# A change to a kernel

A Trainium2 kernel in Tile. Each change is traced through the code before it is run; then its result is given, and at the end why.

## The inputs

From the reference program:

~~~python
D_MODEL = 1024
BATCH = 1
SEQ = 256
DEPTH = 1
GLA_HEADS = 4
GLA_DK = 64
GLA_DV = 128
GLA_LOWRANK = 16
GLA_TAU = 16.0
GLA_CHUNK = 64
MOBA_HEADS = 8
MOBA_DH = 64
MOBA_BLOCK = 256
MOBA_TOPK = 3
MOBA_QCHUNK = 128
REL_BUCKETS = 32
REL_MAX_DIST = 128
MEM_LEN = 256
MEM_HEADS = 4
MEM_DH = 128
N_GROUPS = 4
EXPERTS_PER_GROUP = 8
N_EXPERTS = N_GROUPS * EXPERTS_PER_GROUP
TOPK_IN_GROUP = 2
D_EXPERT = 512
MOE_BLOCK = 128
EPS = 1e-6
GLA_QK = GLA_HEADS * GLA_DK
GLA_V = GLA_HEADS * GLA_DV
MOBA_W = MOBA_HEADS * MOBA_DH
MEM_W = MEM_HEADS * MEM_DH
IN_SPLITS = (GLA_QK, GLA_QK, GLA_V, GLA_V, GLA_LOWRANK, MOBA_W, MOBA_W, MOBA_W, D_MODEL, D_MODEL)
D_IN = sum(IN_SPLITS)
SPLIT_POINTS = tuple(sum(IN_SPLITS[:i + 1]) for i in range(len(IN_SPLITS) - 1))
DEPTH_2 = 2
DIFF_HEADS = 4
DIFF_HEAD_DIM = 64
DIFF_WIDTH = DIFF_HEADS * 2 * DIFF_HEAD_DIM
SB_HEADS = 8
SB_HEAD_DIM = 64
SB_WIDTH = SB_HEADS * SB_HEAD_DIM
IN_COLS = 3 * DIFF_WIDTH + 3 * SB_WIDTH + 2 * D_MODEL
def setup_inputs(seed=0):
    out = dict(first_inputs(seed))
    for name, value in second_inputs(seed + 1).items():
        if name != "x":
            out[name + "_2"] = value
    return out
def setup_inputs(seed=0):
    import zlib
    import numpy as np
    out = dict(_drawn_inputs(seed))
    spreads = {}
    factors = {'g_mem': 4.167,
     'g_cross': 3.888,
     'b_gate_2': 8.0,
     'diff_subln_2': 4.814,
     'norm_ffn_2': 3.074,
     'norm_final_2': 8.043,
     'g_moe': 3.242,
     'b_router_group': 8.0,
     'b_router_expert': 3.523}
    for name, (base, spread) in spreads.items():
        noise = np.random.default_rng([zlib.crc32(name.encode()), seed]).standard_normal(out[name].shape)
        drawn = base * np.exp(spread * noise) if base else spread * noise
        out[name] = __import__('jax').numpy.asarray(drawn.astype(out[name].dtype))
    for name, factor in factors.items():
        out[name] = (out[name] * factor).astype(out[name].dtype)
    return out
~~~

## The kernel

This version passes the check below. Parts that the changes do not touch are left out, as marked.

~~~python
import collections
import functools
import itertools
import math
from contextlib import ExitStack
import numpy as np
import concourse.bass as bass
import concourse.tile as tile
from concourse import mybir
from concourse._compat import with_exitstack
F32 = mybir.dt.float32
F32R = mybir.dt.float32r
# ... lines 13 to 16 left out
P = 128
T = 256
NT = T // P
D = 1024
KD = D // P
KC = 2
RAW = 4
MOE_RAW = 16
LAG = 3
PAST = 16
OVER = 9
GAINS = 8
SECOND = 7
SHARES = 8
WARM = 3
# ... lines 32 to 37 stand in the diff
BUCKET_FROM = [16, 19, 21, 24, 27, 31, 35, 40, 46, 52, 59, 67, 77, 87, 99, 113]
def _bucket(d):
    return d if d < 16 else 16 + sum(d >= b for b in BUCKET_FROM) - 1
def make_consts():
    i = np.arange(P)
    s, c = i[:, None], i[None, :]
    f = np.float32
    cols = {}
    cols["ident"] = (s == c).astype(f)
    cols["tri16"] = ((s <= c) & (s // 64 == c // 64)).astype(f) / f(16.0)
    cols["nlincl"] = -(s >= c).astype(f)
    cols["nones"] = -np.ones((P, P), f)
# ... lines 50 to 59 left out
    cols["order"] = np.broadcast_to(np.arange(32, dtype=f), (P, 32))
# ... lines 61 to 74 left out
    where, at = {}, 0
# ... lines 76 to 80 left out
GROUPS = (("ident", "ones", "before", "comb", "slots", "index", "down_from", "order"), ("tri16", "bucket"),
          ("cos", "sin", "cneg", "kltq", "nlincl", "nones"))
CONSTS, WHERE = make_consts()
@with_exitstack
def forward(ctx: ExitStack, tc: tile.TileContext, a: dict, out: bass.AP, dbg=None, upto=99):
    nc = tc.nc
    mm = nc.tensor.matmul
    const = ctx.enter_context(tc.tile_pool(name="const", bufs=1))
    big = ctx.enter_context(tc.tile_pool(name="big", bufs=1))
# ... lines 90 to 93 left out
    gbp = ctx.enter_context(tc.tile_pool(name="gbp", bufs=1))
    sml = ctx.enter_context(tc.tile_pool(name="sml", bufs=3))
    psm = ctx.enter_context(tc.tile_pool(name="psm", bufs=4, space=bass.MemoryType.PSUM))
    pst = ctx.enter_context(tc.tile_pool(name="pst", bufs=2, space=bass.MemoryType.PSUM))
    psa = ctx.enter_context(tc.tile_pool(name="psa", bufs=2, space=bass.MemoryType.PSUM))
    dram = ctx.enter_context(tc.tile_pool(name="dram", bufs=1, space=bass.MemoryType.DRAM))
    def new(pool, shape, dt=F32, name="t", **kw):
        return pool.tile(shape, dt, name=name, tag=name, **kw)
    def bcast_rows(ap, n=P):
        return bass.AP(tensor=ap.tensor, offset=ap.offset, ap=[[0, n]] + [list(x) for x in ap.ap])
    x = new(big, [P, NT, D], name="x")
# ... lines 105 to 115 left out
    ident = cst("ident")
    mhalf = new(const, [P, 8], name="mhalf")
    nc.vector.memset(mhalf, -0.5)
    def rstd_of(ss, n, dim, name):
        v = new(sml, [P, 8], name="v_" + name)
        nc.vector.tensor_scalar(v[:, :n], ss, 1.0 / dim, EPS, op0=ALU.mult, op1=ALU.add)
# ... lines 122 to 124 left out
    def gain(ap, pool=gbp, eng=nc.sync):
        g = new(pool, [P, D], name="gain")
        eng.dma_start(out=g, in_=bcast_rows(ap))
        return g
    def split(pool, shape, name):
        return new(pool, shape, F32R, name=name + "h"), new(pool, shape, F32R, name=name + "l")
    def free(ins):
        return ins
    def pe_only(ins):
        return keep(ins)
    def transpose_split(src, hi, lo, t, nk, scale=None, order=free):
# ... lines 136 to 142 stand in the diff
            order(nc.vector.tensor_sub(l, ps[:, :nk], h.bitcast(F32)))
        else:
            nc.scalar.activation(h, ps[:, :nk], AF.Copy, scale=scale)
            nc.vector.scalar_tensor_tensor(l, ps[:, :nk], scale, h.bitcast(F32), op0=ALU.mult, op1=ALU.subtract)
    def new_h(pool=big, pre="h"):
        return [split(pool, [P, 4, T], pre + n) for n in "AB"]
    def slices(*halves):
        return [(h[0][:, k], h[1][:, k]) for h in halves for k in range(h[0].shape[1])]
    class Norm:
        def __init__(self, g, pool=big, pre="h"):
            self.g, self.h = g, new_h(pool, pre)
            self.ss = new(sml, [P, 2, NT], name="ss" + pre)
        def feed(self, src, t, half, lag=0):
            hs = slice(half * 512, half * 512 + 512)
            xg = new(tmp, [P, 512], name="xg")
            nc.vector.tensor_mul(xg, src, self.g[:, hs])
            if lag:
                soon(lag, lambda: transpose_split(xg, *self.h[half], t, 4, order=pe_only))
            else:
                transpose_split(xg, *self.h[half], t, 4)
            sq = new(tmp, [P, 512], name="sq", bufs=1)
            nc.scalar.activation(sq, src, AF.Square, accum_out=self.ss[:, half, t:t + 1])
        def feed_later(self, *v):
            self.feed(*v, lag=FEED)
        def done(self):
            s2 = new(sml, [P, NT], name="s2")
            nc.vector.tensor_add(s2, self.ss[:, 0], self.ss[:, 1])
            self.r = rstd_of(s2, NT, D, "n")
            self.xs = slices(*self.h)
            return self
        def scale(self, t):
            return self.r[:, t:t + 1]
    def norm_rows(src, g, out):
        ss = new(sml, [P, 1], name="ss")
        nc.scalar.activation(out, src, AF.Square, accum_out=ss)
        r = rstd_of(ss, 1, D, "n")
        nc.vector.scalar_tensor_tensor(out, src, r[:, 0:1], g, op0=ALU.mult, op1=ALU.mult)
    def scaled(dst, src, r, eng):
        if eng == "s":
            nc.scalar.activation(dst, src, AF.Copy, scale=r)
        else:
            nc.vector.tensor_scalar(dst, src, r, None, op0=ALU.mult)
    def keep(ins):
        return tc.keep_in_program_order(ins)
# ... lines 187 to 189 left out
    def load(parts, kc, n, pool=wraw, tag="raw"):
        raw = chunk(pool, tag, kc, n)
        at = 0
        for src in parts:
            w = src.shape[1]
            nc.sync.dma_start(out=raw[:, :kc, at:at + w], in_=src.rearrange("(k p) n -> p k n", p=P))
            at += w
        return raw
    def high(raw, kc, n, order=free):
        h = chunk(whi, "wh", kc, n, F32R)
        order(nc.scalar.activation(h[:, :kc], raw[:, :kc], AF.Copy))
        return h
    def low(raw, h, kc, n, order=free, eng=nc.vector):
        l = chunk(wlo, "wl", kc, n, F32R)
        order(eng.tensor_sub(l[:, :kc], raw[:, :kc], h[:, :kc].bitcast(F32)))
        return l
    def halves(raw, kc, n, *order):
        h = high(raw, kc, n, *order)
# ... lines 208 to 221 stand in the diff
        step = KC if n == 512 else nk
        chunks = [(k0, min(step, nk - k0)) for k0 in range(0, nk, step)]
        def go(t, k0, kc, wh, wl):
            for i, (part, ww) in enumerate(((0, wh), (1, wh), (0, wl))):
                for k in range(kc):
                    order(mm(ps[t][:, :n], xs[k0 + k][part][:, t * P:(t + 1) * P], ww[:, k, :n],
                             start=(k0 == 0 and i == 0 and k == 0), stop=(k0 + kc == nk and i == 2 and k == kc - 1)))
                    passed()
        held = []
        for c, (k0, kc) in enumerate(chunks):
            ww = wload([p[k0 * P:(k0 + kc) * P, :] for p in parts], kc, n)
            if c < len(chunks) - tail:
                for t in range(NT):
                    go(t, k0, kc, *ww)
            else:
                held.append((k0, kc, *ww))
        if loaded:
            loaded()
        for t in range(NT):
            for c in held:
                go(t, *c)
            evac(t, ps[t])
    def add_to_x(xs, W, then=None, loaded=None, order=free):
        for half in range(2):
            hs = slice(half * 512, (half + 1) * 512)
            def evac(t, ps):
                nc.vector.tensor_add(x[:, t, hs], x[:, t, hs], ps)
                if then:
                    then(x[:, t, hs], t, half)
            dense(xs, [W[:, hs]], 512, evac, 3 if half else 1, loaded if half else None, order)
    def dump(name, ap):
        if dbg is not None and name in dbg:
            nc.sync.dma_start(out=dbg[name], in_=ap)
    gmix = gain(a["g_mix"][0], eng=nc.gpsimd)
    nc.scalar.preload_act_table_set("natural_log_exp_and_others")
    n1 = Norm(gmix)
    for t in range(NT):
        for half in range(2):
            n1.feed(x[:, t, half * 512:half * 512 + 512], t, half)
    n1.done()
    w_in = a["w_in"][0]
    mix = ExitStack()
    mp = mix.enter_context(tc.tile_pool(name="mixp", bufs=1))
# ... lines 265 to 270 left out
    pt = new(psa, [P, 512], name="at")
    for i, (part, ww) in enumerate(((0, wah), (1, wah), (0, wa_l))):
        for k in range(KD):
            mm(pt[:, 0:T], ww[:, k], n1.xs[k][part], start=(i == 0 and k == 0), stop=(i == 2 and k == KD - 1))
    alT = new(mp, [16, T], name="alT")
    nc.vector.tensor_copy(alT, pt[0:16, 0:T])
    pl = new(psa, [P, NT, 256], name="at")
    la = new(mp, [P, NT, 256], name="la")
    for t in range(NT):
        mm(pl[:, t], alT[:, t * P:(t + 1) * P], wal, start=True, stop=True)
        nc.vector.scalar_tensor_tensor(la[:, t], pl[:, t], n1.scale(t), bal, op0=ALU.mult, op1=ALU.add)
    az = new(mp, [P, 512], name="th", bufs=2).rearrange("p (t n) -> p t n", t=NT)
    nc.scalar.activation(az, la, AF.Abs)
    nc.scalar.activation(az, az, AF.Exp, scale=-1.0)
    nc.scalar.activation(az, az, AF.Ln, bias=1.0)
    nc.vector.scalar_tensor_tensor(la, la, 0.0, az, op0=ALU.min, op1=ALU.subtract)
    pbt = new(psa, [P, 2, T], name="at")
# ... lines 288 to 291 left out
    nc.scalar.activation(bT, pbt.rearrange("p j (n c) -> p (j n) c", c=64), AF.Copy)
# ... lines 293 to 297 left out
    nc.scalar.activation(eqp, d1, AF.Exp)
    nc.scalar.activation(d1, d1, AF.Exp, scale=-1.0)
    nc.scalar.activation(d2, d2, AF.Exp, scale=-1.0)
    nc.scalar.activation(bT, bT, AF.Exp)
# ... lines 302 to 304 left out
    def evac(t, pp):
        qk = new(tmp, [P, 512], name="rows")
        scaled(qk, pp, n1.scale(t), "s")
        ps = new(pst, [P, 4, P], name="tp")
        for k in range(4):
            nc.tensor.transpose(ps[:, k, :], qk[:, k * P:(k + 1) * P], ident)
        ts = slice(t * P, (t + 1) * P)
        nc.vector.scalar_tensor_tensor(qe[:, :, ts], ps[:, 0:2], 0.125, qe[:, :, ts], op0=ALU.mult, op1=ALU.mult)
        nc.vector.tensor_mul(ke[:, :, ts], ke[:, :, ts], ps[:, 2:4])
        nc.vector.scalar_tensor_tensor(qi[:, :, ts], ps[:, 0:2], 0.125, qi[:, :, ts], op0=ALU.mult, op1=ALU.mult)
        nc.vector.tensor_mul(kd[:, :, ts], kd[:, :, ts], ps[:, 2:4])
    dense(n1.xs, [w_in[:, 0:512]], 512, evac)
# ... lines 317 to 321 left out
    pb = new(psa, [P, 512], name="at")
    mm(pb[0:8, 0:384], rbaug, cst("bucket")[0:33], start=True, stop=True)
    brow = new(tmp, [P, 512], name="rows")[0:8, 0:384]
# ... lines 325 to 329 left out
    bias = new(mp, [P, 8, 384], name="bias")
    for off, cols in ((127, slice(0, 256)), (255, slice(256, 384))):
        skew = bass.AP(tensor=rdram.tensor, offset=rdram.offset + off,
                       ap=[[8 * 384 - 1, P], [384, 8], [1, cols.stop - cols.start]])
        nc.gpsimd.dma_start(out=bias[:, :, cols], in_=skew)
# ... lines 335 to 337 left out
    pk = new(pst, [P, NT, 2, P], name="tp")
    for t in range(NT):
        for j in range(2):
            nc.tensor.transpose(pk[:, t, j], kd[:, j, t * P:(t + 1) * P], ident)
    nc.scalar.activation(kds, pk, AF.Copy)
    attm = new(mp, [P, 2, 2, NT, P], name="attm")
    nc.gpsimd.memset(attm, 0.0)
    for hh in range(2):
        ps = new(psa, [P, 2, NT, P], name="at")
        for j in range(2):
            for t in range(NT):
                ts = slice(t * P, (t + 1) * P)
# ... lines 350 to 354 left out
    def rows_into(dst, nrm):
        return lambda t, ps: scaled(dst[:, t], ps, nrm.scale(t), "sv"[t])
    dense(n1.xs, [w_in[:, 512:1024]], 512, rows_into(vg, n1))
    st = new(mp, [P, 3, 2, 2, P], name="st")
    nc.gpsimd.memset(st, 0.0)
    for n in range(3):
        t, c2 = n // 2, n % 2
        rows = slice(c2 * 64, (c2 + 1) * 64)
        ps = new(psa, [P, 2, 256], name="at")
        for j in range(2):
            mm(ps[:, j], kds[rows, t, j], vg[rows, t, j * 256:(j + 1) * 256], start=True, stop=True)
        for j in range(2):
            for hh in range(2):
                hr = slice(hh * 64, (hh + 1) * 64)
                src = ps[hr, j, hh * P:(hh + 1) * P]
                if n == 0:
                    nc.vector.tensor_copy(st[hr, 0, j, hh], src)
# ... lines 372 to 388 stand in the diff
    og = new(mp, [P, NT, 512], name="og")
    for t in range(NT):
        po = new(psa, [P, 4, P], name="at")
        for h in range(4):
            j, hh = h // 2, h % 2
            mm(po[:, h], attm[:, hh, j, t], vg[:, t, h * P:(h + 1) * P], start=True, stop=False, skip_group_check=True)
            for c2 in range(2):
# ... lines 396 to 398 left out
                mm(po[c2 * 64:(c2 + 1) * 64, h], qi[:, j, n * 64:(n + 1) * 64], st[:, n - 1, j, hh],
                   start=False, stop=True, skip_group_check=True)
        sq = new(tmp, [P, 512], name="sq", bufs=1)
        nc.scalar.activation(sq, po, AF.Square)
        ss = new(sml, [P, 4], name="ss4")
        nc.vector.tensor_reduce(ss, sq.rearrange("p (h d) -> p h d", h=4), axis=AX.X, op=ALU.add)
        r = rstd_of(ss, 4, 128, "g")
# ... lines 406 to 419 stand in the diff
    sums = new(mp, [P, NT, 8], name="sums")
    nmx = new(mp, [P, NT, 8], name="nmx")
    for h in range(8):
        rows = slice((h % 2) * 64, (h % 2) * 64 + 64)
        ps = new(psa, [P, 512], name="at")
        softmax_scores(h, ps, qTm, kTm, rows, h // 2)
        z = bias[:, h]
        nc.vector.tensor_add(z, z, ps[:, 0:384])
# ... lines 428 to 437 stand in the diff
    po = [new(psm, [P, 512], name="mm") for _ in range(NT)]
    for h in range(8):
        pT = transpose_probs(bias[:, h], mp)
        vs = slice(h * 64, (h + 1) * 64)
        mm(po[0][:, vs], pT[:, 2], vm[:, 0, vs], start=True, stop=True, skip_group_check=True)
        mm(po[1][:, vs], pT[:, 0], vm[:, 0, vs], start=True, stop=False, skip_group_check=True)
        mm(po[1][:, vs], pT[:, 1], vm[:, 1, vs], start=False, stop=True, skip_group_check=True)
    rs = new(mp, [P, NT, 8], name="rs")
    nc.vector.reciprocal(rs, sums)
    omT = new(mp, [P, 4, T], F32R, name="qTm"), new(mp, [P, 4, T], F32R, name="kTm")
    for t in range(NT):
        om = new(tmp, [P, 512], name="rows")
# ... lines 450 to 464 stand in the diff
                if bias is None:
# ... lines 466 to 481 stand in the diff
            m = split(pool, [P, 4, T], names[half])
            halves.append(m)
            def evac(t, ps, hs=hs, m=m):
                nc.vector.scalar_tensor_tensor(zg[:, 1, t, hs], zg[:, 1, t, hs], 1.0, ps, op0=ALU.add, op1=ALU.mult)
                nc.vector.tensor_add(zg[:, 0, t, hs], zg[:, 0, t, hs], zg[:, 1, t, hs])
                soon(FEED, lambda: transpose_split(zg[:, 0, t, hs], *m, t, 4, scale=0.5, order=pe_only))
            dense(slices(o2), [W2[:, hs]], 512, evac, tail=2 if half else 1, order=keep)
        add_to_x(slices(*halves), Wout, then, order=keep)
    gates(n1, zg, w_in, 3088)
    ogT = split(mp, [P, 4, T], "mA")
    for t in range(NT):
        th = new(mp, [P, 512], name="th", bufs=2)
        nc.scalar.activation(th, rg[:, t], AF.Tanh, scale=0.5)
        nc.vector.scalar_tensor_tensor(th, th, 1.0, rg[:, t], op0=ALU.add, op1=ALU.mult)
        nc.vector.tensor_mul(th, th, gglab)
        nc.vector.tensor_mul(og[:, t], og[:, t], th)
        transpose_split(og[:, t], *ogT, t, 4, scale=0.5)
    gate_tanh(zg)
    n2 = Norm(gain(a["g_cross"][0]))
    merge(mp, zg, ogT, omT, ("mA", "mB"), a["w_proj_gla"][0], a["w_proj_moba"][0], a["w_out"][0], n2.feed_later)
    n2.done()
    mix.close()
    rawstack = ExitStack()
    rowp = rawstack.enter_context(tc.tile_pool(name="rowp", bufs=1, reuse_waits="tile"))
    moeraw = rawstack.enter_context(tc.tile_pool(name="moeraw", bufs=MOE_RAW, reuse_waits="tile"))
    def finish():
        for t in range(NT):
            nc.sync.dma_start(out=out[0, t * P:(t + 1) * P, :], in_=x[:, t])
# ... lines 510 to 517 stand in the diff
    wg, wu, wd = a["w_exp_gate"][0], a["w_exp_up"][0], a["w_exp_down"][0]
    ahead, ready = collections.deque(), collections.deque()
    def halved(i, h, eng=nc.vector):
        ready.append((h, low(first[i], h, KC, 512, keep, eng)))
    with tc.tile_pool(name="crossp", bufs=1, reuse_waits="tile") as cp:
        qTc = new(cp, [P, 4, T], name="qTc")
        dense(n2.xs, [a["w_cq"][0]], 512, rows_T(qTc, n2, 128.0 ** -0.5), tail=2)
        oT = split(cp, [P, 4, T], "ocT")
        pm = []
        for h in range(4):
            ps = new(psm, [P, NT, T], name="mm")
            for t in range(NT):
                mm(ps[:, t], qTc[:, h, t * P:(t + 1) * P], kTc[:, h], start=True, stop=True)
# ... lines 531 to 534 left out
            for t in range(NT):
                nc.scalar.activation(p[:, t], ps[:, t], AF.Exp, bias=nm[:, t:t + 1], accum_out=sm[:, t:t + 1])
            rc = new(sml, [P, NT], name="rc")
            nc.vector.reciprocal(rc, sm)
            for t in range(NT):
                nc.vector.tensor_scalar(p[:, t], p[:, t], rc[:, t:t + 1], None, op0=ALU.mult)
            pm.append(p)
        for h in range(4):
            p = pm[h]
            pt = new(pst, [P, NT, T], name="tp")
            for b in range(2):
                for t in range(NT):
                    nc.tensor.transpose(pt[:, b, t * P:(t + 1) * P], p[:, t, b * P:(b + 1) * P], ident)
            pT = new(cp, [P, NT, T], name="pTc", bufs=2)
            nc.any.tensor_copy(pT, pt)
            po = new(psa, [P, 512], name="at")
            for b in range(2):
                mm(po[:, 0:T], vc[:, b, h * P:(h + 1) * P], pT[:, b], start=(b == 0), stop=(b == 1))
            nc.scalar.activation(oT[0][:, h], po[:, 0:T], AF.Copy)
            nc.vector.tensor_sub(oT[1][:, h], po[:, 0:T], oT[0][:, h].bitcast(F32))
        gmoe = gain(a["g_moe"][0])
        xgm = new(cp, [P, NT, D], name="xgm")
        ssm = new(sml, [P, 2, NT], name="ssm")
        hTf = [new(big, [P, 4, T], F32R, name=n).bitcast(F32) for n in ("hAh", "hBh")]
# ... lines 559 to 562 left out
        def feed_moe(src, t, half):
            hs = slice(half * 512, half * 512 + 512)
            if half and t == 0:
                pl.extend(new(psm, [P, 512], name="mm") for _ in range(NT))
                for i in range(NT):
                    logits(i, 0)
            nc.vector.tensor_mul(xgm[:, t, hs], src, gmoe[:, hs])
            if half and t == 0:
                halved(0, high(first[0], KC, 512, keep))
            ps = new(pst, [P, 4, P], name="tp")
            for k in range(4):
                keep(nc.tensor.transpose(ps[:, k, :], xgm[:, t, half * 512 + k * P:half * 512 + (k + 1) * P], ident))
            sq = new(tmp, [P, 512], name="sq", bufs=1)
            nc.scalar.activation(sq, src, AF.Square, accum_out=ssm[:, half, t:t + 1])
# ... lines 577 to 579 left out
        xr = new(rowp, [P, NT, D], name="xr")
# ... lines 581 to 587 left out
        add_to_x(slices(oT), a["w_co"][0], feed_moe, lambda: first.extend(
# ... lines 589 to 601 left out
    mp = moe.enter_context(tc.tile_pool(name="moep", bufs=1, reuse_waits="tile"))
    mp2 = moe.enter_context(tc.tile_pool(name="moep2", bufs=1, reuse_waits="tile"))
    def s3(name, n):
        return new(mp, [P, NT, n], name=name)
# ... lines 606 to 608 left out
    before, ones = counting[:, 0], counting[:, 1]
    nc.gpsimd.tensor_copy(before, cst("before"))
# ... lines 611 to 616 left out
    order, down_from = cst("order"), cst("down_from")
    def first_max(v, n, name, op=ALU.is_equal):
        m, at, mi, oh = s3("m" + name, 1), s3("at%d" % n, n), s3("mi" + name, 1), s3("oh" + name, n)
# ... lines 620 to 622 left out
        nc.vector.tensor_reduce(mi, at, axis=AX.X, op=ALU.max)
        keep(tt(oh, at, b3(mi, n), op=op))
        return m, oh
    pk = new(psm, [P, 512], name="mm")
    for _ in range(WARM):
# ... lines 628 to 638 left out
    keep(tt(am, oh1, oh2, op=ALU.add))
# ... lines 640 to 662 left out
        for fn, args in agenda.pop(clock[0], ()):
# ... lines 664 to 672 left out
        ps = new(pst, [P, 4, 2, 2, 32], name="tp")
# ... lines 674 to 678 left out
    def put(k0, ps, units=(0, 1)):
        views = [(xs2[i][:, k0:k0 + 4, 0::2], ps[:, :, i]) for i in units]
        for v, src in views:
            keep(nc.scalar.copy(v[:, :, :, 0], src))
        for v, src in views:
# ... lines 684 to 692 left out
        keep(tt(e2, m2, m1, op=ALU.subtract))
# ... lines 694 to 696 left out
        keep(nc.vector.tensor_reduce(gs, ge, axis=AX.X, op=ALU.add))
        keep(nc.vector.tensor_scalar(den, e2, 1.0, None, op0=ALU.add))
# ... lines 699 to 702 left out
        keep(tt(den, den, pg, op=ALU.mult))
        yield
        keep(tt(e2, e2, den, op=ALU.mult))
        keep(tt(wt, oh1, b3(den, 32), op=ALU.mult))
        yield
        keep(tt(oh2, oh2, b3(e2, 32), op=ALU.mult))
        yield
        keep(tt(wt, wt, oh2, op=ALU.add))
# ... lines 711 to 751 left out
        for src, go in chunks:
# ... lines 753 to 766 left out
        ps = new(psm, [P, 512], name="mm")
# ... lines 768 to 778 left out
    def up(u):
# ... lines 780 to 783 left out
        ps = new(psm, [P, 2, 4, 64], name="mm")
# ... lines 785 to 788 left out
        def hidden():
# ... lines 790 to 792 left out
            hs = hs2[u % 2]
# ... lines 794 to 810 left out
        for half in range(2):
            at(LAG - 2 + 2 * half, lambda *v: keep(nc.scalar.copy(*v)), Yg[u][:, half], Y[half])
    def scatter(units, first, step, lag):
        def piece(t, half):
            hs = slice(half * 512, (half + 1) * 512)
# ... lines 816 to 821 left out
        for half in range(2):
# ... lines 823 to 825 left out
        ps = new(pst, [P, 512], name="tp")
# ... lines 827 to 830 left out
    def hs(half):
        return slice(half * 512, half * 512 + 512)
    def add(t, half, u):
        lhs, rhs = (ident, x[:, t, hs(half)]) if u is None else (sT[u][:, t * P:(t + 1) * P], Yg[u][:, half])
        keep(mm(sums[half][t], lhs, rhs, start=(u is None), stop=(u == last)))
    def overflow():
# ... lines 837 to 839 left out
        with tc.For_i(0, n, 1) as i:
            idt = new(mp, [1, 1], I32, name="idt")
            nc.sync.dma_start(out=idt, in_=iddram[bass.ds(i, 1)].rearrange("(o n) -> o n", o=1))
            for t in range(NT):
                for half in range(2):
                    hs = slice(half * 512, half * 512 + 512)
# ... lines 846 to 924 left out
    xg, tp = {}, {}
    def feed(v):
        t, half = v
        xg[v] = new(tmp, [P, 512], name="xg")
        keep(nc.vector.tensor_mul(xg[v], sums[half][t], g12[:, hs(half)]))
    def turn(v):
        tp[v] = new(pst, [P, 4, P], name="tp")
        for k in range(4):
            keep(nc.tensor.transpose(tp[v][:, k, :], xg[v][:, k * P:(k + 1) * P], ident))
    def place(v, part):
        t, half = v
# ... lines 936 to 938 left out
        else:
            keep(nc.vector.tensor_sub(l, tp[v], h.bitcast(F32)))
    def store(v):
        t, half = v
        keep(nc.scalar.copy(x[:, t, hs(half)], sums[half][t]))
    a0, a1, b0, b1 = both
    for v in (a0, a1):
        add(*v, last)
        store(v)
        feed(v)
    turn(a0)
    add(*b0, last)
# ... lines 951 to 953 left out
    add(*b1, last)
    store(b0)
    feed(b0)
# ... lines 957 to 960 left out
    feed(b1)
# ... lines 962 to 966 left out
    for t, half in both:
        sq = new(tmp, [P, 512], name="sq", bufs=1)
        nc.scalar.activation(sq, x[:, t, hs(half)], AF.Square, accum_out=n3.ss[:, half, t:t + 1])
    n3.done()
    for t, half in both:
        v = x[:, t, hs(half)]
        nc.vector.tensor_mul(v, v, gf[:, hs(half)])
# ... lines 974 to 979 left out
    r2 = rstd_of(s2, NT, D, "f")
    for t in range(NT):
        nc.vector.tensor_scalar(x[:, t], x[:, t], n3.scale(t), None, op0=ALU.mult)
# ... lines 983 to 992 left out
    cneg, kltq, nlincl, nones = cst("cneg"), cst("kltq"), cst("nlincl"), cst("nones")
    def heads8(v):
        return v.rearrange("p (h d) -> p h d", h=8)
    def layer(l, nrm, nxt):
        lam_init = 0.8 - 0.6 * math.exp(-0.3 * l)
        W = a["w_in_2"][l]
        tc.keep_in_program_order(nc.scalar.preload_act_table_set("natural_log_exp_and_others"))
        with tc.tile_pool(name="attp%d" % l, bufs=1, reuse_waits="tile") as ap:
# ... lines 1001 to 1005 left out
            nc.vector.tensor_reduce(nlam, lq, axis=AX.X, op=ALU.add)
            nc.scalar.activation(nlam, nlam, AF.Exp)
            nc.vector.tensor_sub(nlam[:, 0:1], nlam[:, 1:2], nlam[:, 0:1])
            nc.vector.tensor_scalar(nlam[:, 0:1], nlam[:, 0:1], -lam_init, None, op0=ALU.add)
            sub = new(ap, [P, P], name="sub")
            nc.gpsimd.dma_start(out=sub, in_=bcast_rows(a["diff_subln_2"][l]))
# ... lines 1012 to 1025 stand in the diff
                        nc.vector.scalar_tensor_tensor(o, v, r, c.to_broadcast(list(o.shape)), op0=ALU.mult, op1=ALU.mult)
                    times(a8, src, ct[:, t:t + 1])
# ... lines 1028 to 1047 stand in the diff
                for c in range(2):
                    for t, ks in ((0, slice(256, 384)), (1, slice(0, 256))):
                        nc.scalar.activation(z[:, c, ks], z[:, c, ks], AF.Exp, bias=nm[:, c, t:t + 1], accum_out=sm[:, c, t:t + 1])
                nc.vector.reciprocal(sm, sm)
                nc.vector.tensor_scalar(sm[:, 1], sm[:, 1], nlam[:, 0:1], None, op0=ALU.mult)
# ... lines 1053 to 1067 stand in the diff
                nc.vector.tensor_reduce(ss, sq.rearrange("p (h d) -> p h d", h=4), axis=AX.X, op=ALU.add)
                r = rstd_of(ss, 4, 128, "d")
# ... lines 1070 to 1113 stand in the diff
            merge(ap, zg, odT, osT, ("odT", "osT"), a["w_o_diff_2"][l], a["w_o_sb_2"][l], a["w_out_2"][l], n5.feed_later)
            n5.done()
        Wf = a["w_ffn_in_2"][l]
        F = Wf.shape[1] // 2
        NF = F // P
        with tc.tile_pool(name="ffnp%d" % l, bufs=1, reuse_waits="tile") as fp:
            gT = split(fp, [P, NF, T], "gT")
            for b in range(F // 256):
                def evac(t, ps, b=b):
                    sg = new(tmp, [P, 512], name="rows")[:, 0:256]
                    r = n5.scale(t)
                    nc.scalar.activation(sg, ps[:, 0:256], AF.Sigmoid, scale=r)
                    nc.vector.scalar_tensor_tensor(sg, ps[:, 0:256], r, sg, op0=ALU.mult, op1=ALU.mult)
                    nc.vector.scalar_tensor_tensor(sg, ps[:, 256:512], r, sg, op0=ALU.mult, op1=ALU.mult)
                    soon(SOON, lambda: transpose_split(sg, gT[0][:, 2 * b:2 * b + 2], gT[1][:, 2 * b:2 * b + 2], t, 2, order=pe_only))
                dense(n5.xs, [Wf[:, b * 256:(b + 1) * 256], Wf[:, F + b * 256:F + (b + 1) * 256]], 512, evac,
                      tail=2 if b == 0 else 1, order=keep)
            n6 = nxt() if nxt else None
            add_to_x(slices(gT), a["w_ffn_out_2"][l], n6.feed_later if n6 else None, order=keep)
        return n6.done() if n6 else None
    n4 = layer(0, n3, lambda: Norm(gain(a["norm_attn_2"][1])))
    if upto <= 4:
        return finish()
    class Last:
        def __init__(self):
            self.g = gain(a["norm_final_2"])
            self.ss = new(sml, [P, 2, NT], name="ssl")
        def feed_later(self, src, t, half):
            sq = new(tmp, [P, 512], name="sq", bufs=1)
            ss = self.ss[:, half, t:t + 1]
            nc.scalar.activation(sq, src, AF.Square, accum_out=ss)
            if half == 0:
                nc.vector.tensor_scalar(ss, ss, 1.0 / D, EPS, op0=ALU.mult, op1=ALU.add)
                nc.vector.tensor_mul(src, src, self.g[:, 0:512])
                return
            v, r = new(sml, [P, 1], name="vl"), new(sml, [P, 1], name="rl")
            nc.vector.scalar_tensor_tensor(v, ss, 1.0 / D, self.ss[:, 0, t:t + 1], op0=ALU.mult, op1=ALU.add)
            nc.gpsimd.tensor_tensor(r, v, mhalf[:, 0:1], op=ALU.pow)
            nc.scalar.activation(x[:, t, 0:512], x[:, t, 0:512], AF.Copy, scale=r)
            nc.vector.scalar_tensor_tensor(src, src, r, self.g[:, 512:1024], op0=ALU.mult, op1=ALU.mult)
            for i, eng in enumerate((nc.scalar, nc.sync)):
                eng.dma_start(out=out[0, t * P:(t + 1) * P, i * 512:(i + 1) * 512], in_=x[:, t, i * 512:(i + 1) * 512])
# ... lines 1156 to 1161 stand in the diff
        'w_in_2', 'b_gate_2', 'diff_lambda_2', 'diff_subln_2', 'w_o_diff_2', 'w_o_sb_2', 'w_out_2', 'norm_ffn_2',
        'w_ffn_in_2', 'w_ffn_out_2', 'norm_final_2']
def kernel(**inputs):
    import concourse.bacc as bacc
    from concourse.bass_utils import run_bass_kernel_spmd
    nc = bacc.Bacc("TRN2", target_bir_lowering=False, num_devices=1)
    arrays, args = {}, {}
    for name in _INS + ["consts"]:
        v = CONSTS if name == "consts" else np.ascontiguousarray(inputs[name])
        arrays[f"in_{name}_dram"] = v
        args[name] = nc.dram_tensor(f"in_{name}_dram", v.shape, mybir.dt.from_np(v.dtype), kind="ExternalInput").ap()
    out = nc.dram_tensor("out_dram", (1, T, D), F32, kind="ExternalOutput").ap()
    with tile.TileContext(nc) as tc:
        forward(tc, args, out)
    r = run_bass_kernel_spmd(nc, [arrays], core_ids=[0])
    return r.results[0]["out_dram"]
~~~

## The check

Each version is built for the chip and then run in the instruction-level simulator with its race detector on. The run must end, and the outputs must be finite and agree with the reference within bounds. A version can fail by a data race, a semaphore race, a deadlock, NaN or inf, wrong values, a read of memory that it has not written, or a refusal by the build. The simulator fills memory that was never written with NaN and refuses most reads of bytes that still belong to an earlier tile. Tile gives a tile its slot at its first write; tiles of one tag take their slots in the order in which the code first writes them, while other ready work may be reordered; a deadlock over slots is found when the kernel is built. The race detector takes semaphore waits and drains, with what follows from them, as order. Queue order serves between TensorE's matmuls and transposes, except in the row-tile case below; on another engine it does not order a compute instruction's write after an earlier compute instruction's read, whatever the distance. It also counts as data races, when nothing orders them, two engines on one PSUM bank and 32-partition quadrant, reads included; two matmuls from different row tiles of one tiling mode into one bank and quadrant; and two Pool instructions in which different Q7 cores both read or both write the same 16 partitions, the cores being counted from each operand's start partition. A wait on an engine's compute instruction covers its earlier compute instructions. Most reads of SBUF or PSUM bytes last written under another tensor's name are refused, padding included.

## Change 1, to the kernel above

~~~diff
--- before.py
+++ after.py
@@ -32,6 +32,13 @@
 ADDS = 3
 FEED = 16
 SOON = 16
+TURN = 16
+DIFF = 24
+SOFTMAX = 36
+PROBS = 12
+STICK_FROM = 24
+STICK = 24
+LOGS = 24
 ADDX = (2, 5, 3, 7)
 EPS = 1e-6
 NEG = -1e30
@@ -136,7 +143,7 @@
         ps = new(pst, [P, 4, P], name="tp")
         for k in range(nk):
             order(nc.tensor.transpose(ps[:, k, :], src[:, k * P:(k + 1) * P], ident))
-        order = (lambda ins: ins) if order is pe_only else order
+        order = free if order is pe_only else order
         h, l = hi[:, :, t * P:(t + 1) * P], lo[:, :, t * P:(t + 1) * P]
         if scale is None:
             order(nc.scalar.activation(h, ps[:, :nk], AF.Copy))
@@ -208,14 +215,15 @@
         return h, low(raw, h, kc, n, *order)
     def wload(parts, kc, n):
         return halves(load(parts, kc, n), kc, n)
-    waiting = collections.deque()
-    def soon(n, fn):
-        waiting.append([n, fn])
+    waiting, products = [], [0]
+    def soon(n, fn, *args):
+        waiting.append((products[0] + n, fn, args))
     def passed():
-        for v in waiting:
-            v[0] -= 1
-        while waiting and waiting[0][0] <= 0:
-            waiting.popleft()[1]()
+        products[0] += 1
+        due = [v for v in waiting if v[0] <= products[0]]
+        waiting[:] = [v for v in waiting if v[0] > products[0]]
+        for _, fn, args in due:
+            fn(*args)
     def dense(xs, parts, n, evac, tail=1, loaded=None, order=free):
         nk = len(xs)
         ps = [new(psm, [P, 512], name="mm") for _ in range(NT)]
@@ -372,17 +380,30 @@
                 else:
                     nc.vector.scalar_tensor_tensor(st[hr, n, j, hh], st[hr, n - 1, j, hh], dec[hr, j * 4 + n:j * 4 + n + 1],
                                                    src, op0=ALU.mult, op1=ALU.add)
+    mem = new(mp, [P, 2, NT, D], name="zg")[:, 0]
+    for t in range(NT):
+        nc.sync.dma_start(out=mem[:, t], in_=a["mem"][0, t * P:(t + 1) * P, :])
+    nmem = Norm(gain(a["g_mem"]), mp, "m")
+    for half in range(2):
+        for t in range(NT):
+            nmem.feed(mem[:, t, half * 512:half * 512 + 512], t, half)
+    nmem.done()
     vm = new(mp, [P, NT, 512], name="vm")
     qTm = new(mp, [P, 4, T], name="qTm")
     kTm = new(mp, [P, 4, T], name="kTm")
-    def rows_T(dst, nrm, scale=1.0):
+    def to_T(src, dst, t, scale, order):
+        ps = new(pst, [P, 4, P], name="tp")
+        for k in range(4):
+            order(nc.tensor.transpose(ps[:, k, :], src[:, k * P:(k + 1) * P], ident))
+        nc.scalar.activation(dst[:, :, t * P:(t + 1) * P], ps, AF.Copy, scale=scale)
+    def rows_T(dst, nrm, scale=1.0, lag=0):
         def evac(t, pp):
             qm = new(tmp, [P, 512], name="rows")
             scaled(qm, pp, nrm.scale(t), "vs"[t])
-            ps = new(pst, [P, 4, P], name="tp")
-            for k in range(4):
-                nc.tensor.transpose(ps[:, k, :], qm[:, k * P:(k + 1) * P], ident)
-            nc.scalar.activation(dst[:, :, t * P:(t + 1) * P], ps, AF.Copy, scale=scale)
+            if lag:
+                soon(lag, to_T, qm, dst, t, scale, keep)
+            else:
+                to_T(qm, dst, t, scale, free)
         return evac
     for i, dst in ((0, qTm), (1, kTm)):
         dense(n1.xs, [w_in[:, 1552 + 512 * i:2064 + 512 * i]], 512, rows_T(dst, n1, 0.125 if i == 0 else 1.0))
@@ -406,14 +427,6 @@
         nc.vector.tensor_mul(og[:, t].rearrange("p (h d) -> p h d", h=4), po,
                              r[:, 0:4].rearrange("p (h o) -> p h o", o=1).to_broadcast([P, 4, P]))
     dense(n1.xs, [w_in[:, 2576:3088]], 512, rows_into(vm, n1))
-    mem = new(mp, [P, 2, NT, D], name="zg")[:, 0]
-    for t in range(NT):
-        nc.sync.dma_start(out=mem[:, t], in_=a["mem"][0, t * P:(t + 1) * P, :])
-    nmem = Norm(gain(a["g_mem"]), mp, "m")
-    for half in range(2):
-        for t in range(NT):
-            nmem.feed(mem[:, t, half * 512:half * 512 + 512], t, half)
-    nmem.done()
     def softmax_scores(h, ps, qT, kT, rows, j):
         mm(ps[:, 0:256], qT[rows, j, P:2 * P], kT[rows, j, 0:256], start=True, stop=True)
         mm(ps[:, 256:384], qT[rows, j, 0:P], kT[rows, j, 0:P], start=True, stop=True)
@@ -428,10 +441,15 @@
         for t, ks in ((0, slice(256, 384)), (1, slice(0, 256))):
             nc.vector.tensor_reduce(nmx[:, t, h:h + 1], z[:, ks], axis=AX.X, op=ALU.max, negate=True)
             nc.scalar.activation(z[:, ks], z[:, ks], AF.Exp, bias=nmx[:, t, h:h + 1], accum_out=sums[:, t, h:h + 1])
-    def transpose_probs(p, pool):
+    kTc = new(big, [P, 4, T], name="kTc")
+    vc = new(big, [P, NT, 512], name="vc")
+    w_ckv = a["w_ckv"][0]
+    dense(nmem.xs, [w_ckv[:, 0:512]], 512, rows_T(kTc, nmem))
+    dense(nmem.xs, [w_ckv[:, 512:1024]], 512, rows_into(vc, nmem))
+    def transpose_probs(p, pool, order=free):
         ps = new(pst, [P, 512], name="tp")
         for b in range(3):
-            nc.tensor.transpose(ps[:, b * P:(b + 1) * P], p[:, b * P:(b + 1) * P], ident)
+            order(nc.tensor.transpose(ps[:, b * P:(b + 1) * P], p[:, b * P:(b + 1) * P], ident))
         pT = new(pool, [P, 3, P], name="pT", bufs=2)
         nc.any.tensor_copy(pT, ps[:, 0:384].rearrange("p (b q) -> p b q", b=3))
         return pT
@@ -450,15 +468,10 @@
         nc.vector.tensor_mul(om.rearrange("p (h d) -> p h d", h=8), po[t].rearrange("p (h d) -> p h d", h=8),
                              rs[:, t].rearrange("p (h o) -> p h o", o=1).to_broadcast([P, 8, 64]))
         transpose_split(om, *omT, t, 4)
-    kTc = new(big, [P, 4, T], name="kTc")
-    vc = new(big, [P, NT, 512], name="vc")
-    w_ckv = a["w_ckv"][0]
-    dense(nmem.xs, [w_ckv[:, 0:512]], 512, rows_T(kTc, nmem))
-    dense(nmem.xs, [w_ckv[:, 512:1024]], 512, rows_into(vc, nmem))
     rg = new(mp, [P, NT, 512], name="rg")
     dense(n1.xs, [w_in[:, 1024:1536]], 512, rows_into(rg, n1))
     zg = new(mp, [P, 2, NT, D], name="zg")
-    def gates(nrm, zg, W, base, bias=None):
+    def gates(nrm, zg, W, base, bias=None, order=free):
         for i in range(4):
             def evac(t, ps):
                 dst = zg[:, i // 2, t, (i % 2) * 512:(i % 2) * 512 + 512]
@@ -466,16 +479,16 @@
                     scaled(dst, ps, nrm.scale(t), "s")
                 else:
                     nc.vector.scalar_tensor_tensor(dst, ps, nrm.scale(t), bias[:, i * 512:(i + 1) * 512], op0=ALU.mult, op1=ALU.add)
-            dense(nrm.xs, [W[:, base + 512 * i:base + 512 * (i + 1)]], 512, evac)
+            dense(nrm.xs, [W[:, base + 512 * i:base + 512 * (i + 1)]], 512, evac, order=order)
     def gate_tanh(zg):
         for i in range(2):
             nc.scalar.activation(zg[:, i], zg[:, i], AF.Tanh, scale=0.5)
     def merge(pool, zg, o1, o2, names, W1, W2, Wout, then):
         for half in range(2):
             hs = slice(half * 512, (half + 1) * 512)
-            def evac(t, ps):
+            def evac(t, ps, hs=hs):
                 nc.vector.scalar_tensor_tensor(zg[:, 0, t, hs], zg[:, 0, t, hs], 1.0, ps, op0=ALU.add, op1=ALU.mult)
-            dense(slices(o1), [W1[:, hs]], 512, evac)
+            dense(slices(o1), [W1[:, hs]], 512, evac, order=keep)
         halves = []
         for half in range(2):
             hs = slice(half * 512, (half + 1) * 512)
@@ -510,8 +523,8 @@
     if upto <= 1:
         return finish()
     shared = [(big, "hAl"), (big, "hAh"), (big, "hBh")] + [(wraw, "raw")] * RAW
-    free = [(moeraw, "raw")] * MOE_RAW + [(big, n) for n in ("kTc", "vc", "hBl")] + [(gbp, "gain")]
-    raws = itertools.cycle(free[:-1] + shared[:1] + shared[3:] + free[-1:] + shared[1:3])
+    places = [(moeraw, "raw")] * MOE_RAW + [(big, n) for n in ("kTc", "vc", "hBl")] + [(gbp, "gain")]
+    raws = itertools.cycle(places[:-1] + shared[:1] + shared[3:] + places[-1:] + shared[1:3])
     closing = []
     def nextraw():
         return next(v for v in raws if not closing or v[0] is not big or v[1] in ("kTc", "vc"))
@@ -1012,14 +1025,9 @@
             nc.vector.tensor_scalar(sub, sub, 1.0 - lam_init, None, op0=ALU.mult)
             bg = new(ap, [P, 2 * D], name="bg")
             nc.gpsimd.dma_start(out=bg, in_=bcast_rows(a["b_gate_2"][l]))
-            def to_T(src, dst, t, scale=1.0):
-                ps = new(pst, [P, 4, P], name="tp")
-                for k in range(4):
-                    nc.tensor.transpose(ps[:, k, :], src[:, k * P:(k + 1) * P], ident)
-                nc.scalar.activation(dst[:, :, t * P:(t + 1) * P], ps, AF.Copy, scale=scale)
             qkT = [new(ap, [P, 4, T], name=n) for n in ("dqT", "dkT")]
             for i in range(2):
-                def evac(t, ps):
+                def evac(t, ps, i=i):
                     ra, rb_ = new(tmp, [P, 512], name="rows"), new(ap, [P, 512], name="th", bufs=2)
                     src, a8, b8, r = heads8(ps), heads8(ra), heads8(rb_), nrm.scale(t)
                     def times(o, v, c):
@@ -1028,20 +1036,20 @@
                     times(b8[:, :, 0:32], src[:, :, 32:64], snt[:, t:t + 1, 0:32])
                     times(b8[:, :, 32:64], src[:, :, 0:32], snt[:, t:t + 1, 32:64])
                     nc.vector.tensor_add(ra, ra, rb_)
-                    to_T(ra, qkT[i], t, scale=0.125 if i == 0 else 1.0)
-                dense(nrm.xs, [W[:, 512 * i:512 * (i + 1)]], 512, evac, tail=2 if i == 0 else 1)
+                    soon(TURN, to_T, ra, qkT[i], t, 0.125 if i == 0 else 1.0, keep)
+                dense(nrm.xs, [W[:, 512 * i:512 * (i + 1)]], 512, evac, tail=2 if i == 0 else 1, order=keep)
             dv = new(ap, [P, NT, 512], name="dv")
-            dense(nrm.xs, [W[:, 1024:1536]], 512, rows_into(dv, nrm))
             qT, kT = qkT
             od = new(ap, [P, NT, 512], name="od")
-            for h in range(4):
+            odT = split(ap, [P, 4, T], "odT")
+            def diff_scores(h):
                 z = new(ap, [P, 2, 384], name="z", bufs=2)
                 nm, sm = new(sml, [P, 2, NT], name="dnm"), new(sml, [P, 2, NT], name="dsm")
                 for c in range(2):
                     rows = slice(c * 64, (c + 1) * 64)
                     ps = new(psa, [P, 512], name="at")
-                    mm(ps[:, 0:256], qT[rows, h, P:2 * P], kT[rows, h, 0:256], start=True, stop=True)
-                    mm(ps[:, 256:384], qT[rows, h, 0:P], kT[rows, h, 0:P], start=True, stop=True)
+                    keep(mm(ps[:, 0:256], qT[rows, h, P:2 * P], kT[rows, h, 0:256], start=True, stop=True))
+                    keep(mm(ps[:, 256:384], qT[rows, h, 0:P], kT[rows, h, 0:P], start=True, stop=True))
                     nc.vector.tensor_add(z[:, c], ps[:, 0:384], cneg)
                 nc.vector.tensor_reduce(nm[:, :, 1], z[:, :, 0:256], axis=AX.X, op=ALU.max, negate=True)
                 nc.vector.tensor_reduce(nm[:, :, 0], z[:, :, 256:384], axis=AX.X, op=ALU.max, negate=True)
@@ -1053,15 +1061,20 @@
                 for t, ks in ((0, slice(256, 384)), (1, slice(0, 256))):
                     nc.vector.tensor_scalar(z[:, 1, ks], z[:, 1, ks], sm[:, 1, t:t + 1], None, op0=ALU.mult)
                     nc.vector.scalar_tensor_tensor(z[:, 0, ks], z[:, 0, ks], sm[:, 0, t:t + 1], z[:, 1, ks], op0=ALU.mult, op1=ALU.add)
-                wT = transpose_probs(z[:, 0], ap)
+                soon(SOFTMAX, diff_turn, h, z)
+            def diff_turn(h, z):
+                soon(PROBS, diff_out, h, transpose_probs(z[:, 0], ap, keep))
+            def diff_out(h, wT):
                 hs = slice(h * P, (h + 1) * P)
                 po = new(psa, [P, NT, P], name="at")
-                mm(po[:, 0], wT[:, 2], dv[:, 0, hs], start=True, stop=True)
-                mm(po[:, 1], wT[:, 0], dv[:, 0, hs], start=True, stop=False)
-                mm(po[:, 1], wT[:, 1], dv[:, 1, hs], start=False, stop=True)
+                keep(mm(po[:, 0], wT[:, 2], dv[:, 0, hs], start=True, stop=True))
+                keep(mm(po[:, 1], wT[:, 0], dv[:, 0, hs], start=True, stop=False))
+                keep(mm(po[:, 1], wT[:, 1], dv[:, 1, hs], start=False, stop=True))
                 nc.any.tensor_copy(od[:, :, hs], po)
-            odT = split(ap, [P, 4, T], "odT")
-            for t in range(NT):
+                if h == 3:
+                    for t in range(NT):
+                        soon(1 + 8 * t, diff_norm, t)
+            def diff_norm(t):
                 sq = new(tmp, [P, 512], name="sq", bufs=1)
                 nc.scalar.activation(sq, od[:, t], AF.Square)
                 ss = new(sml, [P, 4], name="ss4")
@@ -1070,44 +1083,55 @@
                 for h in range(4):
                     hs = slice(h * P, (h + 1) * P)
                     nc.vector.scalar_tensor_tensor(od[:, t, hs], od[:, t, hs], r[:, h:h + 1], sub, op0=ALU.mult, op1=ALU.mult)
-                transpose_split(od[:, t], *odT, t, 4)
-            skT = [new(ap, [P, 4, T], name=n) for n in ("dqT", "dkT")]
+                soon(SOFTMAX, lambda: transpose_split(od[:, t], *odT, t, 4, order=pe_only))
+            for h in range(4):
+                soon(TURN + 8 + DIFF * h, diff_scores, h)
+            dense(nrm.xs, [W[:, 1024:1536]], 512, rows_into(dv, nrm), order=keep)
+            skT = [new(ap, [P, 4, T], name=n) for n in ("sqT", "skT")]
             for i in range(2):
-                dense(nrm.xs, [W[:, 1536 + 512 * i:2048 + 512 * i]], 512, rows_T(skT[i], nrm, 0.125 if i == 0 else 1.0))
+                dense(nrm.xs, [W[:, 1536 + 512 * i:2048 + 512 * i]], 512, rows_T(skT[i], nrm, 0.125 if i == 0 else 1.0, TURN), order=keep)
             sv = new(ap, [P, NT, 512], name="sv")
-            dense(nrm.xs, [W[:, 2560:3072]], 512, rows_into(sv, nrm))
             sqT, skT = skT
             osT = split(ap, [P, 4, T], "osT")
             def diag(v):
                 return v.rearrange("p (b q) -> p b q", b=3)[:, 0::2]
             kq2 = kltq[:, None, :].to_broadcast([P, 2, P])
-            for j in range(4):
-                po = new(pst, [P, 512], name="tp")
-                for c in range(2):
-                    rows = slice(c * 64, (c + 1) * 64)
-                    ps = new(psa, [P, 512], name="at")
-                    mm(ps[:, 0:256], skT[rows, j, 0:P], sqT[rows, j, :], start=True, stop=False, skip_group_check=True)
-                    mm(ps[:, 256:384], skT[rows, j, P:2 * P], sqT[rows, j, P:2 * P], start=False, stop=False, skip_group_check=True)
-                    lr = new(ap, [P, 384], name="lr", bufs=2)
-                    nc.scalar.activation(lr, ps[:, 0:384], AF.Abs)
-                    nc.scalar.activation(lr, lr, AF.Exp, scale=-1.0)
-                    nc.scalar.activation(lr, lr, AF.Ln, bias=1.0)
-                    nc.vector.scalar_tensor_tensor(lr, ps[:, 0:384], 0.0, lr, op0=ALU.max, op1=ALU.add)
-                    nc.vector.tensor_mul(diag(lr), diag(lr), kq2)
-                    mm(ps[:, 0:256], nlincl, lr[:, 0:256], start=False, stop=False, skip_group_check=True)
-                    mm(ps[:, 128:256], nones, lr[:, 256:384], start=False, stop=False, skip_group_check=True)
-                    mm(ps[:, 256:384], nlincl, lr[:, 256:384], start=False, stop=True, skip_group_check=True)
-                    aw = new(ap, [P, 384], name="aw", bufs=2)
-                    nc.scalar.activation(aw, ps[:, 0:384], AF.Exp)
-                    nc.vector.scalar_tensor_tensor(diag(aw), diag(aw), 3e38, kq2, op0=ALU.min, op1=ALU.mult)
-                    h = 2 * j + c
-                    vs = slice(h * 64, (h + 1) * 64)
-                    mm(po[rows, 0:256], sv[:, 0, vs], aw[:, 0:256], start=True, stop=False, skip_group_check=True)
-                    mm(po[rows, 128:256], sv[:, 1, vs], aw[:, 256:384], start=False, stop=True, skip_group_check=True)
-                nc.scalar.activation(osT[0][:, j], po[:, 0:256], AF.Copy)
-                nc.vector.tensor_sub(osT[1][:, j], po[:, 0:256], osT[0][:, j].bitcast(F32))
+            po = {}
+            def stick_scores(j, c):
+                rows = slice(c * 64, (c + 1) * 64)
+                ps = new(psa, [P, 512], name="at")
+                keep(mm(ps[:, 0:256], skT[rows, j, 0:P], sqT[rows, j, :], start=True, stop=False, skip_group_check=True))
+                keep(mm(ps[:, 256:384], skT[rows, j, P:2 * P], sqT[rows, j, P:2 * P], start=False, stop=False, skip_group_check=True))
+                lr = new(ap, [P, 384], name="lr", bufs=2)
+                nc.scalar.activation(lr, ps[:, 0:384], AF.Abs)
+                nc.scalar.activation(lr, lr, AF.Exp, scale=-1.0)
+                nc.scalar.activation(lr, lr, AF.Ln, bias=1.0)
+                nc.vector.scalar_tensor_tensor(lr, ps[:, 0:384], 0.0, lr, op0=ALU.max, op1=ALU.add)
+                nc.vector.tensor_mul(diag(lr), diag(lr), kq2)
+                soon(LOGS, stick_sums, j, c, ps, lr)
+            def stick_sums(j, c, ps, lr):
+                keep(mm(ps[:, 0:256], nlincl, lr[:, 0:256], start=False, stop=False, skip_group_check=True))
+                keep(mm(ps[:, 128:256], nones, lr[:, 256:384], start=False, stop=False, skip_group_check=True))
+                keep(mm(ps[:, 256:384], nlincl, lr[:, 256:384], start=False, stop=True, skip_group_check=True))
+                aw = new(ap, [P, 384], name="aw", bufs=2)
+                nc.scalar.activation(aw, ps[:, 0:384], AF.Exp)
+                nc.vector.scalar_tensor_tensor(diag(aw), diag(aw), 3e38, kq2, op0=ALU.min, op1=ALU.mult)
+                soon(PROBS, stick_out, j, c, aw)
+            def stick_out(j, c, aw):
+                if c == 0:
+                    po[j] = new(pst, [P, 512], name="tp")
+                rows, v = slice(c * 64, (c + 1) * 64), po[j]
+                vs = slice((2 * j + c) * 64, (2 * j + c + 1) * 64)
+                keep(mm(v[rows, 0:256], sv[:, 0, vs], aw[:, 0:256], start=True, stop=False, skip_group_check=True))
+                keep(mm(v[rows, 128:256], sv[:, 1, vs], aw[:, 256:384], start=False, stop=True, skip_group_check=True))
+                if c:
+                    nc.scalar.activation(osT[0][:, j], v[:, 0:256], AF.Copy)
+                    nc.vector.tensor_sub(osT[1][:, j], v[:, 0:256], osT[0][:, j].bitcast(F32))
+            for i, v in enumerate(itertools.product(range(4), range(2))):
+                soon(STICK_FROM + STICK * i, stick_scores, *v)
+            dense(nrm.xs, [W[:, 2560:3072]], 512, rows_into(sv, nrm), order=keep)
             zg = new(ap, [P, 2, NT, D], name="zg")
-            gates(nrm, zg, W, 3072, bias=bg)
+            gates(nrm, zg, W, 3072, bias=bg, order=keep)
             keep(nc.scalar.preload_act_table_set("sigmoid_and_others"))
             gate_tanh(zg)
             n5 = Norm(gain(a["norm_ffn_2"][l]))
@@ -1156,6 +1180,7 @@
         def done(self):
             return None
     layer(1, n4, Last)
+    assert not waiting
 _INS = ['x', 'mem', 'g_mem', 'rel_bias', 'g_mix', 'w_in', 'w_alpha_up', 'b_alpha', 'g_gla_head', 'w_proj_gla',
         'w_proj_moba', 'w_out', 'g_cross', 'w_cq', 'w_ckv', 'w_co', 'g_moe', 'w_router_group', 'b_router_group',
         'w_router_expert', 'b_router_expert', 'w_exp_gate', 'w_exp_up', 'w_exp_down', 'g_final', 'norm_attn_2',
~~~

### Trace

1. The diff, hunk by hunk.
- New lags: TURN 16, DIFF 24, SOFTMAX 36, PROBS 12, STICK_FROM 24, STICK 24, LOGS 24.
- `transpose_split`: the lambda becomes `free`; the list `free` is renamed `places`.
- `soon`/`passed`: absolute due counts; callbacks take arguments.
- `mem` and `nmem` move earlier (tags zg, gain, mAh..mBl, xg, sq, tp).
- `to_T` becomes shared; `rows_T` gains `lag` (tags rows, tp).
- The `kTc`/`vc` denses move before the MoBA output matmuls (tag mm).
- `gates` and `merge` get `order`; `hs=hs` is bound.
- Layer 2: differential and stick-breaking attention become deferred callbacks run between dense matmuls (psa "at", 2 slots; pst "tp", 2 slots; z, pT, lr, aw, 2 slots each). New tags sqT, skT, 4 KiB per partition each.
- `assert not waiting` at the end.

2. Clock. One dense with nk=8, KC=2 has 4 chunks × 2 t × 6 matmuls = 48 `passed()` calls. With tail=1, evac(0) comes at 42 and evac(1) at 48. With tail=2 they come at 36 and 48. Nested `soon` appends happen after `waiting[:]` is rebuilt, so they are kept. Due items run in insertion order.

3. Does `free` still name the function? The old list shadowed it inside `forward`, and the rename to `places` removes that. `to_T(qm, dst, t, scale, free)` for `qTc` and the layer's `order = free if ...` both call the function. Any use of the list in omitted lines cannot be checked.

4. Mix reordering. `nmem` is written before `dense(nmem.xs, ...)`. The mem tile in tag zg is last read by `nmem.feed`, long before `zg` is written. The gain slot (bufs=1) passes from gmix, whose last reader is `n1.feed`. The `kTc` denses finish before `po = [new(psm ...)]`, so mm slots are not over-held. `mA` is reused by `ogT` only after those denses.

5. q/k transposes, layer clock from 0. Dense q: evacs at 36 and 48, `to_T` at 52 and 64. Dense k: evacs at 90 and 96, `to_T` at 106 and 112. The first scores come at 96+16+8 = 120, after both writes of `kT`. Tag "rows": ra(q0) is read at 52 and ra(q1) at 64, before the allocations at 90 and 96, so two tiles at most are live. The bufs of `tmp` are in omitted lines.

6. Differential timeline. Scores at 120, 144, 168, 192; turns (+36) at 156, 180, 204, 228; outs (+12) at 168, 192, 216, 240. `dv` is written at 138 and 144, before the first `diff_out` at 168. At h=3: `diff_norm` at 241 and 249, transposes into `odT` at 277 and 285.

7. Is z short of slots? `z` has bufs=2. z0 is written at 120 and last read by the turn at 156; z2 is written at 168. z1 is read at 180 and z3 written at 192. Each slot frees before reuse. pT0 lives 156 to 168, pT1 180 to 192; one live at a time. At 168, `diff_scores(2)` (inserted earlier) takes two "at" tiles, each released by `tensor_add(z[:, c], ps[:, 0:384], cneg)`. Then `diff_out(0)`'s `po` waits for one; that add needs only z slot 0, freed at 156. No cycle forms.

8. Stick q/k. Dense sq runs 144 to 192, `to_T` at 202 and 208. Dense sk runs 192 to 240, evacs at 234 and 240, `to_T` at 250 and 256. The separate tags sqT/skT avoid overwriting dqT/dkT, still read at 192. First `stick_scores` is at 240+24 = 264, after 256. `sv` is written at 282 and 288; the first `stick_out` is at 264+24+12 = 300.

9. Stick timeline, i = 0..7: scores at 264+24i, sums at 288+24i, out at 300+24i. The last are 432, 456, 468. The gates run 288 to 480, so `osT[:, 3]` is written at 468, before `merge` builds its denses. Nothing is left waiting from this phase.

10. Slots of "at" during sticks. ps_i lives from scores(i) until the Exp in sums(i). At 288, scores(1) (inserted first) takes slot 1, then sums(0) runs and its Exp frees slot 0. At 312, scores(2) needs slot 0: released by the Exp of sums(0), which depends only on matmuls issued at 288. Middle trip, 360: scores(4) takes ps_2's slot, freed after sums(2) at 336, while ps_3 is live. Last, 432: ps_7 takes ps_5's slot, freed at 408. `lr` follows the same pattern: lr_0 is read at 288, lr_2 written at 312. aw_i lives for 12 counts only.

11. Slots of "tp". po[0] lives 300 to 324, po[1] 348 to 372, and so on to 468. The other tp users (250, 256, 277, 285) are earlier and short-lived; gates use none. Two slots suffice.

12. Do interleaved matmuls clear written-bits of the open stick group? The Trainium skill, "PSUM — Partial Sum Buffer", says `first_mm` clears bits only in the bank containing the output, on the quadrants written. ps_i holds its own bank while live; the gate denses start in psm banks, and scores(i+1) in the other psa bank. So `start=False` sums still accumulate on columns 0:384. For `po[j]`, c=0 writes partitions 0 to 63 and c=1 partitions 64 to 127, each with its own `start=True`: different quadrants.

13. Row tiles into one bank? Scores use K=64 rows at 0 or 64. Within one ps tile both matmuls use the same row tile. Across tiles, diff c=0 and c=1 alternate slots, and reuse of a slot waits on the VectorE or ScalarE reader, which itself waited on the earlier matmuls. The sums are K=128, another tiling mode, and wait on `lr` through semaphores. Each hazard is ordered by a wait.

14. Kept order against data flow. Every kept TensorE instruction depends on work issued earlier in program order (steps 5 to 11), so the chain adds no backward edge. The kept table preload before `gate_tanh` follows the Exp of sums(7) at 456; a table order affects speed only, since the builder's handling is not shown.

15. End of kernel. The FFN `soon(SOON, ...)` items at 42+16 (36+16 for b = 0, with tail=2) and 48+16 fire inside the following dense. In the `add_to_x(slices(gT))` dense, the last `gT` slices are read in the last chunk, well after count 16. `Last.feed_later` defers nothing, so the assert holds. `n6.feed_later` items for half 1 fire 16 counts into the next layer's first dense; with tail=2 the hB slices (chunks 2, 3) are held until count 24, which is after 16.

16. Space. `attp` grows by 8 KiB per partition; the total cannot be formed from the printed lines. Earlier `mem` loading uses the existing zg tag.

17. Weighing. No read precedes its writer and no slot cycle was found. The riskiest new access is scores(i+2) reusing an "at" bank while ps_(i+1) stays open; it is closed by `nc.scalar.activation(aw, ps[:, 0:384], AF.Exp)` in `stick_sums`, issued 24 counts earlier. Remaining risks are the extra 8 KiB and a scheduling deadlock over unseen pools. The version is expected to pass.

Verdict before the run: it passes the check (chance of passing: 69 in 100).

### Result

The version passed the check.

## Why change 1 passed

A near version read memory that it had not written, or went out of bounds:

~~~text
RuntimeError: Attempt to read data for sbuf tensor osTh_8089 (id: 1828) accessed memory that's potentially conflicting with
  - raw_7287 (line 108, id: 1671)
~~~

From that version to this one:

~~~diff
--- before.py
+++ after.py
@@ -37,6 +37,6 @@
 SOFTMAX = 36
 PROBS = 12
-STICK_FROM = 72
-STICK = 32
+STICK_FROM = 24
+STICK = 24
 LOGS = 24
 ADDX = (2, 5, 3, 7)
~~~

The exposed place is the last write of `osT`. `stick_out` is deferred, and a read that the code issues before the write finds the slot's old bytes. The rule comes from the code: `passed()` runs a callback only when the count of dense matmuls reaches its due count.

Counting from the layer's first dense, the sticks are queued at 240. The last pair (j=3, c=1) writes `osT[0][:, j]` at 240 + STICK_FROM + 7·STICK + LOGS + PROBS. With 24 and 24 this is 240+24+168+24+12 = 468.

The gates end at 480. The two `slices(o1)` denses of `merge` take 24 counts each, so `dense(slices(o2), ...)` starts after 528 and first reads slice 3 of `osTh` at matmul 542. `STICK_FROM = 24` and `STICK = 24` keep the write 74 counts ahead.

The near version had 72 and 32, giving 240+72+224+24+12 = 572, after 542. Slice 2 was written at 508, still in time. The message says that a read of `osTh_8089` hit memory conflicting with `raw_7287`: bytes that still belonged to an earlier tile. It does not name the instruction; in the printed code the only readers of the `osTh` that `stick_out` writes are the `tensor_sub` that follows each write and the `slices(o2)` matmuls, and by the counts the first read of an unwritten slice is matmul 542 on slice 3. On a chip it would multiply stale data (not run). The simulator pass settles nothing about the chip.

The trace in hindsight. Step 9 decided it: `osT[:, 3]` is written at 468, before `merge`. Step 17 ranked the reuse of an "at" bank as riskiest; the near run points to `osT`.

Step 15 is false in part: "items for half 1 fire 16 counts into the next layer's first dense". With tail 3 and full chunks, 18 matmuls follow evac(0), so the t=0 item fires 2 counts before that dense ends; only t=1 carries over.

Step 14, "affects speed only", was a guess about the builder. Step 8's reason for the separate tags does not follow from its own counts: the first write of `sqT` comes at 202, after the last read of `dqT` and `dkT` at 192. Steps 3, 5 and 16 rested on left-out lines. The pass settles the doubts on the extra 8 KiB and on a slot deadlock at build.

To carry over. When work is deferred by a count of matmuls, add up the whole chain of lags for the last item and compare it with the count at which the first reader of its output is issued. Repeat the sum whenever a lag constant changes.
